# A change to a kernel

A Trainium2 kernel in Tile. Each change is traced through the code before it is run; then its result is given, and at the end why.

## The inputs

From the reference program:

~~~python
D_MODEL = 1024
BATCH = 1
SEQ = 1024
DEPTH = 1
PLE_DIM = 256
MIX_WIDTH = D_MODEL
ATTN_WIDTH = MIX_WIDTH // 2
SGU_WIDTH = MIX_WIDTH - ATTN_WIDTH
HEAD_DIM = 64
N_ATTN_HEADS = ATTN_WIDTH // HEAD_DIM
N_SGU_GROUPS = 4
SGU_GROUP_DIM = SGU_WIDTH // N_SGU_GROUPS
SGU_CHUNK = 128
DILATION_PAIRS = ((128, 1), (512, 4), (2048, 16))
QBLK = 128
D_FF = ((8 * D_MODEL + 3 * 256 - 1) // (3 * 256)) * 256
PROJ_COLS = 3 * ATTN_WIDTH + 2 * SGU_WIDTH
EPS = 1e-6
NEG = -1e30
kernel_name = "hybrid_dilated_attn_gmlp_block"
_drawn_inputs = setup_inputs
def setup_inputs(seed: int = 0) -> dict:
    key = jax.random.key(seed)
    ks = jax.random.split(key, 20)
    f32 = jnp.float32
    def nrm(k, shape, scale):
        return jax.random.normal(k, shape, f32) * scale
    def gain(k, shape):
        return 1.0 + 0.05 * jax.random.normal(k, shape, f32)
    L = DEPTH
    return {
        "x": jax.random.normal(ks[0], (BATCH, SEQ, D_MODEL), f32),
        "p": jax.random.normal(ks[1], (DEPTH, BATCH, SEQ, PLE_DIM), f32),
        "ln_pre_mix": gain(ks[2], (L, D_MODEL)),
        "w_in": nrm(ks[3], (L, D_MODEL, PROJ_COLS), D_MODEL ** -0.5),
        "sgu_ln_g": gain(ks[4], (L, SGU_GROUP_DIM)),
        "sgu_ln_b": nrm(ks[5], (L, SGU_GROUP_DIM), 0.02),
        "w_spatial": nrm(ks[6], (L, N_SGU_GROUPS, SGU_CHUNK, SGU_CHUNK), SGU_CHUNK ** -0.5),
        "b_spatial": gain(ks[7], (L, N_SGU_GROUPS, SGU_CHUNK)),
        "attn_out_norm": gain(ks[8], (L, ATTN_WIDTH)),
        "sgu_out_norm": gain(ks[9], (L, SGU_WIDTH)),
        "w_out": nrm(ks[10], (L, MIX_WIDTH, D_MODEL), MIX_WIDTH ** -0.5),
        "ln_post_mix": gain(ks[11], (L, D_MODEL)),
        "ln_pre_ffn": gain(ks[12], (L, D_MODEL)),
        "w_gate_up": nrm(ks[13], (L, D_MODEL, 2 * D_FF), D_MODEL ** -0.5),
        "w_down": nrm(ks[14], (L, D_FF, D_MODEL), D_FF ** -0.5),
        "ln_post_ffn": gain(ks[15], (L, D_MODEL)),
        "w_pe_gate": nrm(ks[16], (L, D_MODEL, D_MODEL), D_MODEL ** -0.5),
        "b_pe_gate": nrm(ks[17], (L, D_MODEL), 0.02),
        "w_pe_proj": nrm(ks[18], (L, PLE_DIM, D_MODEL), PLE_DIM ** -0.5),
    }
def setup_inputs(seed=0):
    import zlib
    import numpy as np
    out = dict(_drawn_inputs(seed))
    spreads = {}
    factors = {'sgu_ln_g': 15.116, 'sgu_ln_b': 30.38, 'b_pe_gate': 29.152, 'b_spatial': 4.555}
    for name, (base, spread) in spreads.items():
        noise = np.random.default_rng([zlib.crc32(name.encode()), seed]).standard_normal(out[name].shape)
        drawn = base * np.exp(spread * noise) if base else spread * noise
        out[name] = __import__('jax').numpy.asarray(drawn.astype(out[name].dtype))
    for name, factor in factors.items():
        out[name] = (out[name] * factor).astype(out[name].dtype)
    return out
~~~

## The kernel

This version passes the check below. Lines that stand in the diff are not repeated here, as marked.

~~~python
# ... lines 1 to 3 stand in the diff
import concourse.tile as tile
from concourse import mybir
from concourse._compat import with_exitstack
F32 = mybir.dt.float32
F32R = mybir.dt.float32r
AF = mybir.ActivationFunctionType
ALU = mybir.AluOpType
PSUM = bass.MemoryType.PSUM
P = 128
S = 1024
D = 1024
NT = S // P
KT = D // P
H = 8
HD = 64
AW = 512
FF = 2816
PLE = 256
# ... lines 22 to 36 stand in the diff
        uid[0] += 1
        return f"{s}_{uid[0]}"
    def B(dt=F32, shape=(P, 2048)):
        return blk.tile(list(shape), dt, tag="b", name=nm("b"))
    def M(dt=F32, shape=(P, 1024)):
# ... lines 42 to 54 stand in the diff
        nc.vector.tensor_tensor(out=lo, in0=x, in1=f32(hi), op=ALU.subtract)
    def rows(w, k0, nk, c0, ncol):
        return w[k0 * P : (k0 + nk) * P, c0 : c0 + ncol].rearrange("(k p) n -> p k n", p=P)
    w_in, w_out, w_gu, w_dn = (a[n][0] for n in ("w_in", "w_out", "w_gate_up", "w_down"))
    w_pg, w_pp = a["w_pe_gate"][0], a["w_pe_proj"][0]
    def piece_a(w, c0, kk):
        return (4, [(rows(w, 4 * kk, 4, c0, 512), slice(0, 512))])
    def piece_2(w, c0, c1):
# ... lines 63 to 74 stand in the diff
        if g > 0:
# ... lines 76 to 105 stand in the diff
        nc.sync.dma_start(tile_ap, src.partition_broadcast(P))
    def rstd_from(ssq, n, count):
        r = T1(n)
        nc.gpsimd.tensor_scalar(
            out=r, in0=ssq, scalar1=1.0 / count, scalar2=EPS, op0=ALU.mult, op1=ALU.add
        )
        r2 = T1(n)
        nc.gpsimd.tensor_tensor(out=r2, in0=r, in1=mhalf[:, :n], op=ALU.pow)
        return r2
    def sumsq(x, junk):
        acc = T1()
        nc.scalar.activation(junk, x, AF.Square, accum_out=acc)
        return acc
    def norm_apply(dst, x, rstd, g):
        nc.vector.scalar_tensor_tensor(
            out=dst, in0=x, scalar=rstd, in1=g, op0=ALU.mult, op1=ALU.mult
        )
    def transpose_split(src, dst):
        for kk in range(src.shape[1] // 512):
            ps = PB((P, 4, P))
# ... lines 126 to 131 stand in the diff
    def mm3(ps, l, r, first, last):
# ... lines 133 to 214 stand in the diff
                op0=ALU.subtract, op1=ALU.mult,
# ... lines 216 to 494 stand in the diff
    dist = row + (S - P) - col
    count = sum(
# ... lines 497 to 506 stand in the diff
        'w_down', 'ln_post_ffn', 'w_pe_gate', 'b_pe_gate', 'w_pe_proj']
def kernel(**inputs):
    import concourse.bacc as bacc
    from concourse.bass_utils import run_bass_kernel_spmd
    nc = bacc.Bacc("TRN2", target_bir_lowering=False, num_devices=1, dynamic_dma_scratch_size=1024)
    arrays, aps = {}, {}
    given = {n: np.ascontiguousarray(inputs[n]) for n in _INS}
    given.update(shape_constants())
    for name, v in given.items():
        arrays[f"in_{name}"] = v
        aps[name] = nc.dram_tensor(f"in_{name}", v.shape, mybir.dt.from_np(v.dtype), kind="ExternalInput").ap()
    out = nc.dram_tensor("out_0", (1, S, D), F32, kind="ExternalOutput").ap()
    with tile.TileContext(nc) as tc:
        hybrid_block(tc, aps, out)
    r = run_bass_kernel_spmd(nc, [arrays], core_ids=[0])
    return r.results[0]["out_0"]
~~~

## The check

Each version is built for the chip and then run in the instruction-level simulator with its race detector on. The run must end, and the outputs must be finite and agree with the reference within bounds. A version can fail by a data race, a semaphore race, a deadlock, NaN or inf, wrong values, a read of memory that it has not written, or a refusal by the build. The simulator fills memory that was never written with NaN and refuses most reads of bytes that still belong to an earlier tile. Tile gives a tile its slot at its first write; tiles of one tag take their slots in the order in which the code first writes them, while other ready work may be reordered; a deadlock over slots is found when the kernel is built. The race detector takes semaphore waits and drains, with what follows from them, as order. Queue order serves between TensorE's matmuls and transposes, except in the row-tile case below; on another engine it does not order a compute instruction's write after an earlier compute instruction's read, whatever the distance. It also counts as data races, when nothing orders them, two engines on one PSUM bank and 32-partition quadrant, reads included; two matmuls from different row tiles of one tiling mode into one bank and quadrant; and two Pool instructions in which different Q7 cores both read or both write the same 16 partitions, the cores being counted from each operand's start partition. A wait on an engine's compute instruction covers its earlier compute instructions. Most reads of SBUF or PSUM bytes last written under another tensor's name are refused, padding included.

## Change 1, to the kernel above

~~~diff
--- before.py
+++ after.py
@@ -1,3 +1,4 @@
+import heapq
 from contextlib import ExitStack
 import numpy as np
 import concourse.bass as bass
@@ -22,15 +23,35 @@
 EPS = 1e-6
 NEG = -1e30
 DILATIONS = ((128, 1), (512, 4), (2048, 16))
+class Weave:
+    def __init__(self):
+        self.now, self.seq, self.heap = 0.0, 0, []
+    def add(self, us):
+        self.now += us
+    def go(self, gen, after=0.0):
+        self.seq += 1
+        heapq.heappush(self.heap, (self.now + after, self.seq, gen))
+    def pump(self):
+        while self.heap and self.heap[0][0] <= self.now:
+            _, _, gen = heapq.heappop(self.heap)
+            wait = next(gen, None)
+            if wait is not None:
+                self.go(gen, wait)
+    def tick(self, us):
+        self.now += us
+        self.pump()
+    def need(self, ready):
+        while not ready():
+            self.now = max(self.now, self.heap[0][0])
+            self.pump()
 @with_exitstack
 def hybrid_block(ctx: ExitStack, tc, a, out):
     nc = tc.nc
-    blk = ctx.enter_context(tc.tile_pool(name="blk", bufs=21))
-    mid = ctx.enter_context(tc.tile_pool(name="mid", bufs=6))
-    sml = ctx.enter_context(tc.tile_pool(name="sml", bufs=4))
-    gpool = ctx.enter_context(tc.tile_pool(name="gpool", bufs=3))
+    blk = ctx.enter_context(tc.tile_pool(name="blk", bufs=18))
+    mid = ctx.enter_context(tc.tile_pool(name="mid", bufs=13))
+    sml = ctx.enter_context(tc.tile_pool(name="sml", bufs=9))
     cst = ctx.enter_context(tc.tile_pool(name="cst", bufs=1))
-    tiny = ctx.enter_context(tc.tile_pool(name="tiny", bufs=8))
+    tiny = ctx.enter_context(tc.tile_pool(name="tiny", bufs=24))
     psp = ctx.enter_context(tc.tile_pool(name="psp", bufs=8, space=PSUM))
     uid = [0]
     def nm(s):
@@ -42,13 +63,11 @@
         return mid.tile(list(shape), dt, tag="m", name=nm("m"))
     def SM(dt=F32, shape=(P, 512)):
         return sml.tile(list(shape), dt, tag="s", name=nm("s"))
-    def G(src):
-        g = gpool.tile([P, 1024], F32, tag="g", name=nm("g"))
-        return g
     def PB(shape=(P, 512)):
         return psp.tile(list(shape), F32, tag="p", name=nm("p"))
     def T1(n=1):
         return tiny.tile([P, 8], F32, tag="t", name=nm("t"))[:, :n]
+    W = Weave()
     def f32(ap):
         return ap.bitcast(F32)
     def split_lo(lo, x, hi):
@@ -63,12 +82,12 @@
         return (8, [(rows(w, 0, 8, c0, P), slice(0, P)), (rows(w, 0, 8, c1, P), slice(P, 2 * P))])
     def piece_r(w, k0):
         return (2, [(rows(w, k0, 2, 0, 1024), slice(0, 1024))])
+    NG = FF // P // 2
     pieces = []
-    for c0 in (2048, 1536, 1024):
+    for c0 in (1024, 2048, 1536):
         pieces += [piece_a(w_in, c0, kk) for kk in range(2)]
     pieces += [piece_2(w_in, p * P, AW + p * P) for p in range(4)]
-    pieces += [piece_a(w_out, nh * 512, kk) for nh in range(2) for kk in range(2)]
-    NG = FF // P // 2
+    pieces += [piece_a(w_out, nh * 512, kk) for kk in (1, 0) for nh in range(2)]
     for g in range(NG + 1):
         if g < NG:
             pieces += [piece_2(w_gu, n * P, FF + n * P) for n in (2 * g, 2 * g + 1)]
@@ -76,30 +95,41 @@
             pieces.append(piece_r(w_dn, 2 * (g - 1)))
     pieces.append(piece_r(w_pp, 0))
     pieces += [piece_a(w_pg, nh * 512, kk) for nh in range(2) for kk in range(2)]
-    ready = []
-    nextp = [0]
-    def load_piece():
-        k, parts = pieces[nextp[0]]
-        nextp[0] += 1
-        w = 2048 // k
-        raw, hi, lo = B(), B(F32R), B(F32R)
-        rv = raw.rearrange("p (k n) -> p k n", k=k)
-        for src, cols in parts:
-            nc.sync.dma_start(rv[:, :, cols], src)
-        for c in range(2):
-            cs = slice(1024 * c, 1024 * (c + 1))
-            nc.scalar.copy(hi[:, cs], raw[:, cs])
-            split_lo(lo[:, cs], raw[:, cs], hi[:, cs])
-        ready.append(tuple(t.rearrange("p (k n) -> p k n", k=k) for t in (hi, lo)))
-    def ahead(n):
-        while nextp[0] < len(pieces) and len(ready) < n:
-            load_piece()
-    def take(n=1, look=2):
-        ahead(n + look)
-        got = [ready.pop(0) for _ in range(n)]
-        return got if n > 1 else got[0]
+    class Stream:
+        def __init__(self):
+            self.loaded, self.taken, self.ready = 0, 0, {}
+        def load(self, delay=8.0):
+            i = self.loaded
+            self.loaded += 1
+            k, parts = pieces[i]
+            raw = B()
+            rv = raw.rearrange("p (k n) -> p k n", k=k)
+            for src, cols in parts:
+                nc.sync.dma_start(rv[:, :, cols], src)
+            W.go(self.split(i, raw, k), delay)
+        def split(self, i, raw, k):
+            hi, lo = B(F32R), B(F32R)
+            for c in range(4):
+                cs = slice(512 * c, 512 * (c + 1))
+                nc.scalar.copy(hi[:, cs], raw[:, cs])
+                split_lo(lo[:, cs], raw[:, cs], hi[:, cs])
+                if c < 3:
+                    yield 1.0
+            self.ready[i] = tuple(t.rearrange("p (k n) -> p k n", k=k) for t in (hi, lo))
+        def ahead(self, n, delay=8.0):
+            while self.loaded < min(len(pieces), self.taken + n):
+                self.load(delay)
+        def take(self, n=1, look=1):
+            self.ahead(n + look)
+            got = []
+            for _ in range(n):
+                W.need(lambda: self.taken in self.ready)
+                got.append(self.ready.pop(self.taken))
+                self.taken += 1
+            return got if n > 1 else got[0]
+    stream = Stream()
     ident = cst.tile([P, P], F32, name="ident")
-    stat = cst.tile([P, 64], F32, name="stat")
+    fold = cst.tile([P, HD], F32, name="fold")
     mhalf = cst.tile([P, 8], F32, name="mhalf")
     nc.vector.memset(mhalf, -0.5)
     def bcast(tile_ap, src):
@@ -126,6 +156,7 @@
             for j in range(4):
                 c = (4 * kk + j) * P
                 nc.tensor.transpose(ps[:, j, :], src[:, c : c + P], ident)
+            W.add(0.43)
             hi, lo = dst(kk)
             nc.scalar.copy(hi, ps)
             split_lo(lo, ps, hi)
@@ -133,82 +164,114 @@
         nc.tensor.matmul(ps, l[0], r[0], start=first, stop=False)
         nc.tensor.matmul(ps, l[0], r[1], start=False, stop=False)
         nc.tensor.matmul(ps, l[1], r[0], start=False, stop=last)
+    def gemm(ps, terms):
+        for i, (l, r) in enumerate(terms):
+            mm3(ps, l, r, i == 0, i == len(terms) - 1)
+            W.add(0.648)
+            if i % 4 == 3 and i < len(terms) - 1:
+                W.pump()
     class Feat:
         def __init__(self):
-            self.t = {}
+            self.t, self.done = {}, set()
         def tiles(self, half, kk):
             if (half, kk) not in self.t:
                 self.t[half, kk] = tuple(B(F32R, (P, 4, 512)) for _ in range(2))
             return self.t[half, kk]
-        def dst(self, t):
+        def fill(self, t, src):
             c = (t % 4) * P
-            return lambda kk: tuple(x[:, :, c : c + P] for x in self.tiles(t // 4, kk))
+            transpose_split(src, lambda kk: tuple(x[:, :, c : c + P] for x in self.tiles(t // 4, kk)))
+            self.done.add(t)
+        def need(self, *ts):
+            W.need(lambda: all(t in self.done for t in ts))
         def tok(self, t, k):
             c = (t % 4) * P
             return tuple(x[:, k % 4, c : c + P] for x in self.tiles(t // 4, k // 4))
         def wide(self, half, k):
             return tuple(x[:, k % 4, :] for x in self.tiles(half, k // 4))
+    def tok_terms(feat, t, wp):
+        return [
+            (feat.tok(t, k), (wp[k // 4][0][:, k % 4, :], wp[k // 4][1][:, k % 4, :]))
+            for k in range(KT)
+        ]
+    def feat_terms(feat, half, wp, c):
+        return [((wp[0][:, k, c], wp[1][:, k, c]), feat.wide(half, k)) for k in range(KT)]
     x = a["x"][0]
-    g_pre = G(None)
-    nc.sync.dma_start(ident, a["c_ident"])
-    bcast(g_pre, a["ln_pre_mix"][0])
     aT = Feat()
-    def x_tile(t):
-        xt = M()
-        nc.sync.dma_start(xt, x[t * P : (t + 1) * P, :])
+    g_pre = M()
+    xts = {}
+    def x_load(t):
+        xts[t] = M()
+        nc.sync.dma_start(xts[t], x[t * P : (t + 1) * P, :])
+    def x_chain(t):
+        xt = xts.pop(t)
         xn = M()
         rstd = rstd_from(sumsq(xt, xn), 1, D)
         norm_apply(xn, xt, rstd, g_pre)
-        transpose_split(xn, aT.dst(t))
+        yield 3.0
+        aT.fill(t, xn)
+    x_load(0)
+    nc.sync.dma_start(ident, a["c_ident"])
+    bcast(g_pre, a["ln_pre_mix"][0])
+    stream.load(3.0)
+    x_load(1)
+    stream.load(6.0)
+    for t in range(2, 5):
+        x_load(t)
+    for t in range(NT):
+        if t < 5:
+            W.go(x_chain(t), 0.0 if t < 2 else 4.0 * (t - 1))
     lng = cst.tile([P, P], F32, name="lng")
     lnb = cst.tile([P, P], F32, name="lnb")
     bsp = cst.tile([P, 4], F32, name="bsp")
     wsp = cst.tile([P, 4, P], F32, name="wsp")
     wmT = cst.tile([P, 4, P], F32, name="wmT")
+    brow = cst.tile([4, P], F32, name="brow")
+    nc.sync.dma_start(fold, a["c_fold"])
+    bcast(lng, a["sgu_ln_g"][0])
+    bcast(lnb, a["sgu_ln_b"][0])
+    nc.sync.dma_start(brow, a["b_spatial"][0])
+    nc.sync.dma_start(wsp, a["w_spatial"][0].rearrange("g i j -> i g j"))
     def spatial_weights():
-        bcast(lng, a["sgu_ln_g"][0])
-        bcast(lnb, a["sgu_ln_b"][0])
-        nc.sync.dma_start(bsp, a["b_spatial"][0].rearrange("g i -> i g"))
-        nc.sync.dma_start(wsp, a["w_spatial"][0].rearrange("g i j -> i g j"))
         for g in range(4):
             nc.gpsimd.affine_select(
                 out=wsp[:, g, :], in_=wsp[:, g, :], compare_op=ALU.is_ge, fill=0.0,
                 base=0, pattern=[[-1, P]], channel_multiplier=1,
             )
+        yield 4.0
         ps = PB((P, 4, P))
         for g in range(4):
             nc.tensor.transpose(ps[:, g, :], wsp[:, g, :], ident)
         nc.vector.tensor_copy(wmT, ps)
-    def gemm_tok(ps, feat, t, wp, n0=0, n1=512):
-        for k in range(KT):
-            hi, lo = wp[k // 4]
-            mm3(ps, feat.tok(t, k), (hi[:, k % 4, n0:n1], lo[:, k % 4, n0:n1]), k == 0, k == KT - 1)
-    zn = [None, None]
-    us = [None, None]
-    x_tile(0)
-    ahead(1)
-    x_tile(1)
-    ahead(2)
-    wz = take(2, 0)
-    spatial_weights()
+        pb = PB()[:, :4]
+        nc.tensor.transpose(pb, brow, ident[:4, :4])
+        nc.vector.tensor_copy(bsp, pb)
+        W.add(0.5)
+    W.go(spatial_weights(), 20.0)
+    vd = tc.dram_tile([S, AW], F32, name="vd")
+    sgud = tc.dram_tile([S, AW], F32, name="sgud")
+    wv = stream.take(2, 1)
     for t in range(NT):
-        if t + 2 < NT:
-            x_tile(t + 2)
-        if t == 4:
-            ahead(1)
-        if t % 4 == 0:
-            zn[t // 4] = B(F32, (P, 4, 4, P))
-        z = zn[t // 4][:, t % 4]
+        aT.need(t)
+        if t + 5 < NT:
+            x_load(t + 5)
+            W.go(x_chain(t + 5), 8.0)
         ps = PB()
-        gemm_tok(ps, aT, t, wz)
-        nc.scalar.activation(z.rearrange("p g c -> p (g c)"), ps, AF.Gelu_apprx_tanh)
-        st = SM(F32, (P, 4, 8))
-        for g in range(4):
-            nc.vector.bn_stats(st[:, g, :6], z[:, g, :])
+        gemm(ps, tok_terms(aT, t, wv))
+        v = SM()
+        nc.scalar.copy(v, ps)
+        nc.sync.dma_start(vd[t * P : (t + 1) * P, :], v)
+        if t >= 3:
+            stream.ahead(2 + (t - 3) // 2)
+        W.pump()
+    def z_chain(t, z):
+        st = T1(8), T1(8), T1(8), T1(8)
         mv = T1(8).rearrange("p (g c) -> p g c", c=2)
         for g in range(4):
-            nc.vector.bn_aggr(mv[:, g, :], st[:, g, :6])
+            nc.vector.bn_stats(st[g][:, :6], z[:, g, :])
+        for g in range(4):
+            nc.vector.bn_aggr(mv[:, g, :], st[g][:, :6])
         rs = rstd_from(mv[:, :, 1], 4, 1.0)
+        yield 2.0
         for g in range(4):
             nc.vector.tensor_scalar(
                 out=z[:, g, :], in0=z[:, g, :], scalar1=mv[:, g, 0:1], scalar2=rs[:, g : g + 1],
@@ -216,279 +279,376 @@
             )
         nc.vector.tensor_tensor(out=z, in0=z, in1=lng.unsqueeze(1).to_broadcast([P, 4, P]), op=ALU.mult)
         nc.vector.tensor_tensor(out=z, in0=z, in1=lnb.unsqueeze(1).to_broadcast([P, 4, P]), op=ALU.add)
-    wu = take(2, 1)
+    def mix_chain(t, z, u):
+        ps = PB((P, 4, P))
+        for g in range(4):
+            nc.tensor.matmul(ps[:, g, :], wmT[:, g, :], z[:, g, :], start=True, stop=True)
+        W.add(0.9)
+        for g in range(4):
+            ug = u[:, g * P : (g + 1) * P]
+            nc.vector.scalar_tensor_tensor(
+                out=ug, in0=ps[:, g, :], scalar=bsp[:, g : g + 1], in1=ug, op0=ALU.add, op1=ALU.mult
+            )
+        nc.sync.dma_start(sgud[t * P : (t + 1) * P, :], u)
+        return
+        yield
+    wz = stream.take(2, 2)
+    wu = stream.take(2, 1)
     for t in range(NT):
-        if t % 4 == 0:
-            us[t // 4] = B(F32, (P, 4, 512))
+        z = SM(F32, (P, 4, P))
         ps = PB()
-        gemm_tok(ps, aT, t, wu)
-        nc.scalar.activation(us[t // 4][:, t % 4, :], ps, AF.Gelu_apprx_tanh)
-    wv = take(2, 1)
-    vs = [None, None]
-    for t in range(NT):
-        if t % 4 == 0:
-            vs[t // 4] = B(F32, (P, 4, 512))
+        gemm(ps, tok_terms(aT, t, wz))
+        nc.scalar.activation(z.rearrange("p g c -> p (g c)"), ps, AF.Gelu_apprx_tanh)
+        W.go(z_chain(t, z), 0.5)
         ps = PB()
-        gemm_tok(ps, aT, t, wv)
-        nc.scalar.copy(vs[t // 4][:, t % 4, :], ps)
-    for half in range(2):
-        for g in range(4):
-            ps = PB((P, 4, P))
-            nc.tensor.matmul(ps, wmT[:, g, :], zn[half][:, :, g, :], start=True, stop=True)
-            ug = us[half][:, :, g * P : (g + 1) * P]
-            nc.vector.scalar_tensor_tensor(
-                out=ug, in0=ps, scalar=bsp[:, g : g + 1], in1=ug, op0=ALU.add, op1=ALU.mult
+        u = SM()
+        gemm(ps, tok_terms(aT, t, wu))
+        nc.scalar.activation(u, ps, AF.Gelu_apprx_tanh)
+        W.go(mix_chain(t, z, u), 3.0)
+        W.pump()
+    qk = {}
+    def project_qk(pr):
+        wp = stream.take(1, 1 if pr < 3 else 2)
+        hi, lo = B(F32R, (P, 2, 1024)), B(F32R, (P, 2, 1024))
+        for half in range(2):
+            cs = slice(half * 512, (half + 1) * 512)
+            for n in range(2):
+                ps = PB()
+                gemm(ps, feat_terms(aT, half, wp, slice(n * P, (n + 1) * P)))
+                sc = HD**-0.5 if n == 0 else 1.0
+                nc.scalar.mul(hi[:, n, cs], ps, sc)
+                nc.vector.scalar_tensor_tensor(
+                    out=lo[:, n, cs], in0=ps, scalar=sc, in1=f32(hi[:, n, cs]),
+                    op0=ALU.mult, op1=ALU.subtract,
+                )
+                W.pump()
+        qk[pr] = (hi, lo)
+    att = [B(F32, (P, 4, AW)) for _ in range(2)]
+    den = cst.tile([P, H, NT], F32, name="den")
+    rden = cst.tile([P, H, NT], F32, name="rden")
+    nc.vector.memset(den, 0.0)
+    units_left = {t: 4 for t in range(4)}
+    after_block = {}
+    pairs_out = {}
+    def unit(pr, hh, Pq, vhl, bias):
+        h = 2 * pr + hh
+        qh, ql = qk[pr]
+        r = slice(hh * HD, (hh + 1) * HD)
+        es = []
+        for i in (2 * Pq, 2 * Pq + 1):
+            n = P * (i + 1)
+            e = M()
+            qs = slice(i * P, (i + 1) * P)
+            prev = None
+            for c0 in range(0, n, 512):
+                c1 = min(n, c0 + 512)
+                ps = PB()[:, : c1 - c0]
+                nc.tensor.matmul(ps, qh[r, 0, qs], qh[r, 1, c0:c1], start=True, stop=False)
+                nc.tensor.matmul(ps, qh[r, 0, qs], ql[r, 1, c0:c1], start=False, stop=False)
+                nc.tensor.matmul(ps, ql[r, 0, qs], qh[r, 1, c0:c1], start=False, stop=True)
+                W.add(3 * max(0.1, 0.216 * (c1 - c0) / 512))
+                m = T1()
+                o = (7 - i) * P
+                nc.vector.tensor_tensor_reduce(
+                    out=e[:, c0:c1], in0=ps, in1=bias[:, o + c0 : o + c1], scale=-1.0,
+                    scalar=3.0e38 if prev is None else prev, op0=ALU.add, op1=ALU.min, accum_out=m,
+                )
+                prev = m
+            nc.scalar.activation(
+                e[:, :n], e[:, :n], AF.Exp, bias=prev, scale=-1.0, accum_out=den[:, h, i : i + 1]
             )
-    qk = []
-    for pr in range(4):
-        hi, lo = take(1, 2 if pr < 2 else 1)
-        t = B(F32, (P, 2, 1024))
-        qk.append(t)
-        for n in range(2):
-            for half in range(2):
-                ps = PB()
-                for k in range(KT):
-                    c = slice(n * P, (n + 1) * P)
-                    mm3(ps, (hi[:, k, c], lo[:, k, c]), aT.wide(half, k), k == 0, k == KT - 1)
-                nc.scalar.mul(t[:, n, half * 512 : (half + 1) * 512], ps, HD**-0.5 if n == 0 else 1.0)
-    dist, logc = G(None), G(None)
-    nc.sync.dma_start(dist, a["c_dist"])
-    nc.sync.dma_start(logc, a["c_logc"])
-    den = cst.tile([P, NT, H, 2], F32, name="den")
-    nc.vector.memset(den, 0.0)
-    att = [B(F32, (P, 4, 512)) for _ in range(2)]
-    for pr in range(4):
-        qh, ql = B(F32R, (P, 2, 1024)), B(F32R, (P, 2, 1024))
-        for n in range(2):
-            nc.scalar.copy(qh[:, n], qk[pr][:, n])
-            split_lo(ql[:, n], qk[pr][:, n], qh[:, n])
-        vhl, bias = [], []
-        for hh in range(2):
-            h = 2 * pr + hh
-            v = M(F32R, (P, 8, P))
-            for half in range(2):
-                src = vs[half][:, :, h * HD : (h + 1) * HD]
-                hi = v[:, 4 * half : 4 * half + 4, 0:HD]
-                nc.scalar.copy(hi, src)
-                split_lo(v[:, 4 * half : 4 * half + 4, HD:], src, hi)
-            vhl.append(v)
-            b = M()
-            nc.vector.scalar_tensor_tensor(
-                out=b, in0=dist, scalar=-(2.0 ** -(h + 1)), in1=logc, op0=ALU.mult, op1=ALU.add
+            es.append(e)
+            yield 0.3
+        yield 3.0
+        nj = 2 * Pq + 2
+        po = PB()[:, :256]
+        todo = []
+        def av():
+            b, eh, el = todo.pop(0)
+            for jj in range(2):
+                j = 2 * b + jj
+                lone = j == nj - 1
+                for s, ee in ((0, eh), (1, el)):
+                    nc.tensor.matmul(
+                        po[:, P:] if lone else po, vhl[:, j, :],
+                        ee[:, jj, :P] if lone else ee[:, jj, :],
+                        start=(j == 0 and s == 0), stop=(lone and s == 1),
+                    )
+                    W.add(0.107)
+        for b in range(nj // 2):
+            ps = PB((P, 2, 256))
+            for jj in range(2):
+                j = 2 * b + jj
+                lone = j == nj - 1
+                for ii in range(1 if lone else 0, 2):
+                    c = (ii if not lone else 0) * P
+                    nc.tensor.transpose(ps[:, jj, c : c + P], es[ii][:, j * P : (j + 1) * P], ident)
+            W.add(0.4)
+            w = 512 if b < nj // 2 - 1 else 384
+            fl = lambda z: z.rearrange("p a b -> p (a b)")[:, :w]
+            eh, el = SM(F32R, (P, 2, 256)), SM(F32R, (P, 2, 256))
+            nc.scalar.copy(fl(eh), fl(ps))
+            split_lo(fl(el), fl(ps), fl(eh))
+            todo.append((b, eh, el))
+            yield 0.8
+            if len(todo) > 1:
+                av()
+        yield 1.0
+        av()
+        oT = M()[:, :256]
+        nc.scalar.copy(oT, po)
+        yield 1.0
+        if (pr, Pq) not in pairs_out:
+            pairs_out[pr, Pq] = PB((P, 2, 2, HD))
+        pt = pairs_out[pr, Pq]
+        for ii in range(2):
+            nc.tensor.matmul(pt[:, ii, hh, :], oT[:, ii * P : (ii + 1) * P], fold, start=True, stop=True)
+        W.add(0.3)
+        t0 = 2 * Pq
+        nc.vector.reciprocal(rden[:, h, t0 : t0 + 2], den[:, h, t0 : t0 + 2])
+        dst = att[t0 // 4][:, t0 % 4 : t0 % 4 + 2, h * HD : (h + 1) * HD]
+        nc.vector.tensor_tensor(
+            out=dst, in0=pt[:, :, hh, :],
+            in1=rden[:, h, t0 : t0 + 2].unsqueeze(2).to_broadcast([P, 2, HD]), op=ALU.mult,
+        )
+        done_units.add((pr, hh, Pq))
+        if h == H - 1:
+            after_block[Pq]()
+    done_units = set()
+    def attention(ratio):
+        for pr in range(4):
+            while pr not in qk:
+                yield 1.0
+            v = M(F32, (P, 8, P))
+            nc.sync.dma_start(
+                v, vd[:, pr * P : (pr + 1) * P].rearrange("(j p) c -> p j c", p=P)
             )
-            bias.append(b)
-        for Pq in range(4):
-            oT = SM(F32, (P, 2, 256))
+            biases, vhls = [], []
             for hh in range(2):
-                h = 2 * pr + hh
-                r = slice(hh * HD, (hh + 1) * HD)
-                es = []
-                for i in (2 * Pq, 2 * Pq + 1):
-                    n = P * (i + 1)
-                    e = M()
-                    qs = slice(i * P, (i + 1) * P)
-                    prev = None
-                    for c0 in range(0, n, 512):
-                        c1 = min(n, c0 + 512)
-                        ps = PB()[:, : c1 - c0]
-                        nc.tensor.matmul(ps, qh[r, 0, qs], qh[r, 1, c0:c1], start=True, stop=False)
-                        nc.tensor.matmul(ps, qh[r, 0, qs], ql[r, 1, c0:c1], start=False, stop=False)
-                        nc.tensor.matmul(ps, ql[r, 0, qs], qh[r, 1, c0:c1], start=False, stop=True)
-                        m = T1()
-                        o = (7 - i) * P
-                        nc.vector.tensor_tensor_reduce(
-                            out=e[:, c0:c1], in0=ps, in1=bias[hh][:, o + c0 : o + c1], scale=-1.0,
-                            scalar=3.0e38 if prev is None else prev, op0=ALU.add, op1=ALU.min, accum_out=m,
-                        )
-                        prev = m
-                    nc.scalar.activation(
-                        e[:, :n], e[:, :n], AF.Exp, bias=prev, scale=-1.0, accum_out=den[:, i, h, 0:1]
-                    )
-                    es.append(e)
-                nj = 2 * Pq + 2
-                eh, el = B(F32R, (P, 8, 256)), B(F32R, (P, 8, 256))
-                for b in range(nj // 2):
-                    ps = PB((P, 2, 256))
-                    for jj in range(2):
-                        j = 2 * b + jj
-                        lone = j == nj - 1
-                        for ii in range(1 if lone else 0, 2):
-                            c = (ii if not lone else 0) * P
-                            nc.tensor.transpose(ps[:, jj, c : c + P], es[ii][:, j * P : (j + 1) * P], ident)
-                    w = 512 if b < nj // 2 - 1 else 384
-                    fl = lambda z: z.rearrange("p a b -> p (a b)")[:, :w]
-                    dh, dl = eh[:, 2 * b : 2 * b + 2, :], el[:, 2 * b : 2 * b + 2, :]
-                    nc.scalar.copy(fl(dh), fl(ps))
-                    split_lo(fl(dl), fl(ps), fl(dh))
-                po = PB()[:, :256]
-                for j in range(nj):
-                    lone = j == nj - 1
-                    for s, ee in ((0, eh), (1, el)):
-                        nc.tensor.matmul(
-                            po[:, P:] if lone else po, vhl[hh][:, j, :],
-                            ee[:, j, :P] if lone else ee[:, j, :],
-                            start=(j == 0 and s == 0), stop=(lone and s == 1),
-                        )
-                nc.scalar.copy(oT[:, hh, :], po)
-            pt = PB((P, 2, 2, P))
+                b = M()
+                nc.sync.dma_start(b, a["c_bias"][2 * pr + hh])
+                biases.append(b)
+            yield 5.0
             for hh in range(2):
-                for ii in range(2):
-                    nc.tensor.transpose(pt[:, hh, ii, :], oT[:, hh, ii * P : (ii + 1) * P], ident)
-            tmp = SM(F32, (P, 512))[:, :256].rearrange("p (h i c) -> p h i c", h=2, i=2)
-            nc.scalar.copy(tmp, pt[:, :, :, HD:])
-            t0 = 2 * Pq
-            dst = att[t0 // 4][:, t0 % 4 : t0 % 4 + 2, 2 * pr * HD : (2 * pr + 2) * HD]
-            dst = dst.rearrange("p i (h c) -> p h i c", h=2)
-            nc.vector.tensor_tensor(out=dst, in0=pt[:, :, :, :HD], in1=tmp, op=ALU.add)
-    g_out, g_post, g_ffn = G(None), G(None), G(None)
+                vhl = M(F32R, (P, 8, P))
+                src = v[:, :, hh * HD : (hh + 1) * HD]
+                nc.scalar.copy(vhl[:, :, 0:HD], src)
+                split_lo(vhl[:, :, HD:], src, vhl[:, :, 0:HD])
+                vhls.append(vhl)
+            for Pq in range(4):
+                for hh in range(2):
+                    W.go(unit(pr, hh, Pq, vhls[hh], biases[hh]))
+                    yield ratio * (0.9 + 1.35 * Pq)
+    project_qk(0)
+    W.go(attention(1.8))
+    for pr in range(1, 4):
+        project_qk(pr)
+    g_out, g_post, g_ffn = M(), M(), M()
     bcast(g_out[:, :AW], a["attn_out_norm"][0])
     bcast(g_out[:, AW:], a["sgu_out_norm"][0])
+    h1d = tc.dram_tile([S, D], F32, name="h1d")
+    fT = Feat()
+    gs, ga = {}, {}
+    def group_chain(t, v, c, dst):
+        xn = SM()
+        rstd = rstd_from(sumsq(v, xn), 1, AW)
+        norm_apply(xn, v, rstd, g_out[:, c])
+        yield 3.0
+        hl = M(F32R, (P, 2, 4, P))
+        transpose_split(xn, lambda kk: (hl[:, 0], hl[:, 1]))
+        dst[t] = hl
+    def sgu_chain(t):
+        u = SM()
+        nc.sync.dma_start(u, sgud[t * P : (t + 1) * P, :])
+        yield 4.0
+        yield from group_chain(t, u, slice(AW, D), gs)
+    def half_terms(hl, wp):
+        return [((hl[:, 0, k], hl[:, 1, k]), (wp[0][:, k, :], wp[1][:, k, :])) for k in range(4)]
+    def attn_done(Pq):
+        def run():
+            for t in (2 * Pq, 2 * Pq + 1):
+                W.go(group_chain(t, att[t // 4][:, t % 4, :], slice(0, AW), ga), 0.5 + (t % 2))
+        return run
+    for Pq in range(4):
+        after_block[Pq] = attn_done(Pq)
+    W.go(sgu_chain(0))
+    W.go(sgu_chain(1))
+    part = [B(F32, (P, 2, D)) for _ in range(4)]
+    ws = stream.take(2, 1)
+    for t in range(NT):
+        W.need(lambda: t in gs)
+        if t + 2 < NT:
+            W.go(sgu_chain(t + 2))
+        hl = gs.pop(t)
+        for nh in range(2):
+            ps = PB()
+            gemm(ps, half_terms(hl, ws[nh]))
+            nc.scalar.copy(part[t // 2][:, t % 2, nh * 512 : (nh + 1) * 512], ps)
+            W.pump()
     bcast(g_post, a["ln_post_mix"][0])
     bcast(g_ffn, a["ln_pre_ffn"][0])
-    rden = cst.tile([P, NT, H], F32, name="rden")
-    h1d = tc.dram_tile([S, D], F32, name="h1d")
-    fT = Feat()
-    wo = take(4, 0)
-    gt = {}
-    def groups(t):
-        nc.vector.reciprocal(rden[:, t], den[:, t, :, 0])
-        av = att[t // 4][:, t % 4, :].rearrange("p (h c) -> p h c", h=H)
-        nc.vector.tensor_tensor(
-            out=av, in0=av, in1=rden[:, t].unsqueeze(2).to_broadcast([P, H, HD]), op=ALU.mult
-        )
-        src = M()
-        for i, v in enumerate((att[t // 4][:, t % 4, :], us[t // 4][:, t % 4, :])):
-            c = slice(i * AW, (i + 1) * AW)
-            rstd = rstd_from(sumsq(v, src[:, c]), 1, AW)
-            norm_apply(src[:, c], v, rstd, g_out[:, c])
-        gh, gl = M(F32R, (P, 8, P)), M(F32R, (P, 8, P))
-        transpose_split(src, lambda kk: (gh[:, 4 * kk : 4 * kk + 4], gl[:, 4 * kk : 4 * kk + 4]))
-        gt[t] = (gh, gl)
-    def project(t):
-        gh, gl = gt.pop(t)
+    def h_chain(t, xt):
+        m = part[t // 2][:, t % 2, :]
+        f = M()
+        rstd = rstd_from(sumsq(m, f), 1, D)
+        norm_apply(m, m, rstd, g_post)
+        nc.vector.tensor_tensor(out=m, in0=m, in1=xt, op=ALU.add)
+        nc.sync.dma_start(h1d[t * P : (t + 1) * P, :], m)
+        yield 3.0
+        rstd = rstd_from(sumsq(m, f), 1, D)
+        norm_apply(f, m, rstd, g_ffn)
+        yield 3.5
+        fT.fill(t, f)
+    wa = stream.take(2, 1)
+    for t in range(NT):
+        W.need(lambda: t in ga)
+        hl = ga.pop(t)
         xt = M()
         nc.sync.dma_start(xt, x[t * P : (t + 1) * P, :])
-        pss = []
-        h1 = M()
-        acc = T1(2)
         for nh in range(2):
             ps = PB()
-            for k in range(KT):
-                hi, lo = wo[2 * nh + k // 4]
-                mm3(ps, (gh[:, k], gl[:, k]), (hi[:, k % 4], lo[:, k % 4]), k == 0, k == KT - 1)
-            nc.scalar.activation(
-                h1[:, nh * 512 : (nh + 1) * 512], ps, AF.Square, accum_out=acc[:, nh : nh + 1]
-            )
-            pss.append(ps)
-        ssq = T1()
-        nc.gpsimd.tensor_tensor(out=ssq, in0=acc[:, 0:1], in1=acc[:, 1:2], op=ALU.add)
-        rstd = rstd_from(ssq, 1, D)
-        for nh in range(2):
-            c = slice(nh * 512, (nh + 1) * 512)
-            norm_apply(h1[:, c], pss[nh], rstd, g_post[:, c])
-        nc.vector.tensor_tensor(out=h1, in0=h1, in1=xt, op=ALU.add)
-        nc.sync.dma_start(h1d[t * P : (t + 1) * P, :], h1)
-        f = xt
-        rstd = rstd_from(sumsq(h1, f), 1, D)
-        norm_apply(f, h1, rstd, g_ffn)
-        transpose_split(f, fT.dst(t))
-    groups(0)
-    for t in range(NT):
-        if t + 1 < NT:
-            groups(t + 1)
-        project(t)
-    acc_t = [B(F32, (P, 2, 1024)) for _ in range(4)]
+            gemm(ps, half_terms(hl, wa[nh]))
+            dst = part[t // 2][:, t % 2, nh * 512 : (nh + 1) * 512]
+            nc.vector.tensor_tensor(out=dst, in0=ps, in1=dst, op=ALU.add)
+            W.pump()
+        W.go(h_chain(t, xt), 0.5)
+    acc_t = [None] * NT
     ys = {}
-    def gate_up(g):
-        yh, yl = B(F32R, (P, 2, 1024)), B(F32R, (P, 2, 1024))
-        ys[g] = (yh, yl)
-        for n in range(2):
-            hi, lo = take(1, 2)
-            for half in range(2):
-                pg, pu = PB(), PB()
-                for m, ps in ((0, pg), (1, pu)):
-                    c = slice(m * P, (m + 1) * P)
-                    for k in range(KT):
-                        mm3(ps, (hi[:, k, c], lo[:, k, c]), fT.wide(half, k), k == 0, k == KT - 1)
-                cs = slice(half * 512, (half + 1) * 512)
+    def gate_up_unit(g, n, half, wp):
+        yh, yl = ys[g]
+        pg, pu = PB(), PB()
+        for m, ps in ((0, pg), (1, pu)):
+            gemm(ps, feat_terms(fT, half, wp, slice(m * P, (m + 1) * P)))
+            if m == 0:
                 sg = SM()
                 nc.scalar.activation(sg, pg, AF.Silu)
-                y = SM()
-                nc.vector.tensor_tensor(out=y, in0=pu, in1=sg, op=ALU.mult)
-                nc.scalar.copy(yh[:, n, cs], y)
-                split_lo(yl[:, n, cs], y, yh[:, n, cs])
-    def down(g, after=None):
+            W.pump()
+        cs = slice(half * 512, (half + 1) * 512)
+        y = SM()
+        nc.vector.tensor_tensor(out=y, in0=pu, in1=sg, op=ALU.mult)
+        nc.scalar.copy(yh[:, n, cs], y)
+        split_lo(yl[:, n, cs], y, yh[:, n, cs])
+    def gate_up(g):
+        ys[g] = B(F32R, (P, 2, 1024)), B(F32R, (P, 2, 1024))
+        if g == 0:
+            wp = stream.take(2, 1)
+            for half in range(2):
+                fT.need(*range(4 * half, 4 * half + 4))
+                for n in range(2):
+                    gate_up_unit(g, n, half, wp[n])
+        else:
+            for n in range(2):
+                wp = stream.take(1, 2)
+                for half in range(2):
+                    gate_up_unit(g, n, half, wp)
+    def down(g):
         yh, yl = ys.pop(g)
-        hi, lo = take(1, 2 if g < NG - 1 else 0)
+        hi, lo = stream.take(1, 2)
         for t in range(NT):
             ts = slice(t * P, (t + 1) * P)
+            if g == 0:
+                acc_t[t] = M()
             for nh in range(2):
                 cs = slice(nh * 512, (nh + 1) * 512)
                 ps = PB()
-                for k in range(2):
-                    mm3(ps, (yh[:, k, ts], yl[:, k, ts]), (hi[:, k, cs], lo[:, k, cs]), k == 0, k == 1)
-                dst = acc_t[t // 2][:, t % 2, cs]
+                gemm(ps, [((yh[:, k, ts], yl[:, k, ts]), (hi[:, k, cs], lo[:, k, cs])) for k in range(2)])
+                dst = acc_t[t][:, cs]
                 if g == 0:
                     nc.vector.tensor_copy(dst, ps)
                 else:
                     nc.vector.tensor_tensor(out=dst, in0=ps, in1=dst, op=ALU.add)
+                W.pump()
+            if g == NG - 1:
+                W.go(ffn_out(t), 0.5)
+    p = a["p"][0][0]
+    h2s = {}
+    embedded = [0]
+    gains = []
+    def ffn_out(t):
+        y = acc_t[t]
+        g_pf = gains[0]
+        h1 = M()
+        nc.sync.dma_start(h1, h1d[t * P : (t + 1) * P, :])
+        junk = M()
+        rstd = rstd_from(sumsq(y, junk), 1, D)
+        norm_apply(y, y, rstd, g_pf)
+        nc.vector.tensor_tensor(out=y, in0=y, in1=h1, op=ALU.add)
+        yield 5.0
+        while t > embedded[0] + 2:
+            yield 1.0
+        hT = B(F32R, (P, 2, 8, P))
+        transpose_split(y, lambda kk: (hT[:, 0, 4 * kk : 4 * kk + 4], hT[:, 1, 4 * kk : 4 * kk + 4]))
+        h2s[t] = (y, hT)
+    def embed_prep():
+        for src in ("ln_post_ffn", "b_pe_gate"):
+            g = M()
+            bcast(g, a[src][0])
+            gains.append(g)
+    pT = []
+    def p_chain():
+        pT.extend(B(F32R, (P, 2, 1024)) for _ in range(2))
+        for t in range(0, NT, 2):
+            pt = SM()
+            nc.sync.dma_start(
+                pt.rearrange("p (t c) -> p t c", t=2),
+                p[t * P : (t + 2) * P, :].rearrange("(t p) c -> p t c", p=P),
+            )
+            yield 5.0
+            ps = PB((P, 4, P))
+            for tt in range(2):
+                for k in range(2):
+                    c = tt * PLE + k * P
+                    nc.tensor.transpose(ps[:, 2 * k + tt, :], pt[:, c : c + P], ident)
+            W.add(0.43)
+            hi, lo = (x[:, :, t * P : (t + 2) * P].rearrange("p k (t c) -> p k t c", t=2) for x in pT)
+            pv = ps.rearrange("p (k t) c -> p k t c", k=2)
+            nc.scalar.copy(hi, pv)
+            split_lo(lo, pv, hi)
     for g in range(NG + 1):
         if g < NG:
             gate_up(g)
+        if g == NG - 1:
+            embed_prep()
+        if g == NG:
+            W.go(p_chain())
         if g > 0:
             down(g - 1)
-    g_pf, b_pe = G(None), G(None)
-    bcast(g_pf, a["ln_post_ffn"][0])
-    bcast(b_pe, a["b_pe_gate"][0])
-    p = a["p"][0][0]
-    pT = tuple(B(F32R, (P, 2, 1024)) for _ in range(2))
-    for t in range(0, NT, 2):
-        ps = PB((P, 4, P))
-        for tt in range(2):
-            pt = SM()[:, :PLE]
-            nc.sync.dma_start(pt, p[(t + tt) * P : (t + tt + 1) * P, :])
-            for k in range(2):
-                nc.tensor.transpose(ps[:, 2 * k + tt, :], pt[:, k * P : (k + 1) * P], ident)
-        hi, lo = (x[:, :, t * P : (t + 2) * P].rearrange("p k (t c) -> p k t c", t=2) for x in pT)
-        pv = ps.rearrange("p (k t) c -> p k t c", k=2)
-        nc.scalar.copy(hi, pv)
-        split_lo(lo, pv, hi)
-    wpp = take(1, 0)
-    wpg = take(4, 0)
-    h2s = {}
-    def finish_ffn(t):
-        y = acc_t[t // 2][:, t % 2, :]
-        h1 = M()
-        nc.sync.dma_start(h1, h1d[t * P : (t + 1) * P, :])
-        h2 = M()
-        rstd = rstd_from(sumsq(y, h2), 1, D)
-        norm_apply(h2, y, rstd, g_pf)
-        nc.vector.tensor_tensor(out=h2, in0=h2, in1=h1, op=ALU.add)
-        hT = B(F32R, (P, 2, 8, P))
-        transpose_split(h2, lambda kk: (hT[:, 0, 4 * kk : 4 * kk + 4], hT[:, 1, 4 * kk : 4 * kk + 4]))
-        h2s[t] = (h2, hT)
-    def embed(t):
-        h2, hT = h2s.pop(t)
+    wpp = stream.take(1, 1)
+    pps = {}
+    for t in range(NT):
         ts = slice(t * P, (t + 1) * P)
+        if t % 2 == 0:
+            pps[t // 2] = B(F32, (P, 2, D))
         for nh in range(2):
             cs = slice(nh * 512, (nh + 1) * 512)
-            pg, pp = PB(), PB()
-            for k in range(KT):
-                hi, lo = wpg[2 * nh + k // 4]
-                mm3(pg, (hT[:, 0, k], hT[:, 1, k]), (hi[:, k % 4], lo[:, k % 4]), k == 0, k == KT - 1)
-            for k in range(2):
-                mm3(pp, (pT[0][:, k, ts], pT[1][:, k, ts]), (wpp[0][:, k, cs], wpp[1][:, k, cs]), k == 0, k == 1)
+            ps = PB()
+            gemm(ps, [((pT[0][:, k, ts], pT[1][:, k, ts]), (wpp[0][:, k, cs], wpp[1][:, k, cs])) for k in range(2)])
+            nc.scalar.copy(pps[t // 2][:, t % 2, cs], ps)
+            W.pump()
+        stream.ahead(min(4, 1 + t // 2))
+    wpg = stream.take(4, 0)
+    b_pe = gains[1]
+    for t in range(NT):
+        W.need(lambda: t in h2s)
+        h2, hT = h2s[t]
+        ts = slice(t * P, (t + 1) * P)
+        pp = pps[t // 2][:, t % 2, :]
+        for nh in range(2):
+            cs = slice(nh * 512, (nh + 1) * 512)
+            ps = PB()
+            gemm(ps, [
+                ((hT[:, 0, k], hT[:, 1, k]),
+                 (wpg[2 * nh + k // 4][0][:, k % 4, :], wpg[2 * nh + k // 4][1][:, k % 4, :]))
+                for k in range(KT)
+            ])
             gate = SM()
-            nc.vector.tensor_tensor(out=gate, in0=pg, in1=b_pe[:, cs], op=ALU.add)
+            nc.vector.tensor_tensor(out=gate, in0=ps, in1=b_pe[:, cs], op=ALU.add)
             nc.scalar.activation(gate, gate, AF.Sigmoid)
-            nc.vector.tensor_tensor(out=gate, in0=pp, in1=gate, op=ALU.mult)
-            nc.vector.tensor_tensor(out=h2[:, cs], in0=h2[:, cs], in1=gate, op=ALU.add)
-        nc.sync.dma_start(out[0][ts, :], h2)
-    finish_ffn(0)
-    for t in range(NT):
-        if t + 1 < NT:
-            finish_ffn(t + 1)
-        embed(t)
+            nc.vector.tensor_tensor(out=gate, in0=pp[:, cs], in1=gate, op=ALU.mult)
+            nc.vector.tensor_tensor(out=gate, in0=gate, in1=h2[:, cs], op=ALU.add)
+            nc.sync.dma_start(out[0][ts, cs], gate)
+            W.pump()
+        embedded[0] = t + 1
 def shape_constants():
     row = np.arange(P)[:, None]
     col = np.arange(S)[None, :]
@@ -497,10 +657,11 @@
         ((dist >= 0) & (dist % d == 0) & (dist <= w)).astype(np.int64) for w, d in DILATIONS
     )
     logc = np.where(count > 0, np.log(np.maximum(count, 1)), NEG)
+    slopes = 2.0 ** -(np.arange(H) + 1.0)
     return {
         "c_ident": np.eye(P, dtype=np.float32),
-        "c_dist": dist.astype(np.float32),
-        "c_logc": logc.astype(np.float32),
+        "c_fold": np.tile(np.eye(HD), (2, 1)).astype(np.float32),
+        "c_bias": (logc - slopes[:, None, None] * dist).astype(np.float32),
     }
 _INS = ['x', 'p', 'ln_pre_mix', 'w_in', 'sgu_ln_g', 'sgu_ln_b', 'w_spatial', 'b_spatial',
         'attn_out_norm', 'sgu_out_norm', 'w_out', 'ln_post_mix', 'ln_pre_ffn', 'w_gate_up',
~~~

### Trace

**Step 1. The hunks.**
- Pools: `blk` 21→18, `mid` 6→13, `sml` 4→9, `tiny` 8→24, and `gpool` goes. `Weave` orders how generator bodies are emitted.
- Weights: `Stream` loads a raw tile and splits it later. The order of `pieces` becomes v, z, u, and w_out goes kk=1 then kk=0.
- `gemm` calls `W.pump()` inside accumulation groups. `Feat` gains `done` and `need`.
- v goes through DRAM tile `vd`, and the SGU result through `sgud`. `bsp` comes from a PE transpose of `brow`.
- Attention becomes generators `unit` and `attention`, with `fold` replacing transpose plus add. `den` changes layout.
- The w_out product is split in two through `part`. FFN accumulators become M tiles. The embed stage uses `pps` and `hT`.
- Constants become `c_fold` and `c_bias`.

**Step 2. SBUF bytes.** `blk` 18·8192=147456, `mid` 13·4096=53248, `sml` 9·2048=18432, `tiny` 24·32=768. `cst`: 512+256+32+512+512+32+2048+2048+512+256+256=6976. The sum is 226880. The active size is 229376; less the kernel's `dynamic_dma_scratch_size=1024` it is 228352. It fits by about 1,300 bytes. PSUM stays at 8 banks.

**Step 3. Weights against their use.** `pieces` starts with c0=1024 (v), 2048 (z), 1536 (u), and the takes are `wv`, `wz`, `wu`. w_out gives (kk=1; nh 0,1), then (kk=0; nh 0,1). `ws` multiplies SGU rows 512..1023, `wa` attention rows. g=0 supplies two gate/up pieces and g=1 two plus down 0; `gate_up(0)`, `gate_up(1)`, `down(0)` take them in that order.

**Step 4. Could a body be emitted before its producer?** For z: `z_chain` is queued at +0.5 and runs at the pump inside the u gemm (+2.59). Its second half is due 2.0 later, about +4.6. `mix_chain` is queued at the end of u (+5.18) plus 3.0. Added time moves both, so z is finished first. `spatial_weights` is due at 20 and then 4 later. The v loop alone adds 8·5.18=41, so `wmT` and `bsp` precede the first mix.

**Step 5. pT has no `need`.** `p_chain` starts before `down(10)`, which adds 16·1.296=20.7. Its chunks come about 5 to 6.5 apart, so the last lands near 27. The embed product for t=6 comes more than 12 after its loop starts, and chunk 0 is long present. Each chunk is emitted before its reader.

**Step 6. Does `after_block` fire early?** It fires when h=7 ends. Units of one Pq have equal numbers of yields, and the heap keys are (time, seq), so hh=0 stays ahead of hh=1 at each step, and earlier pairs start earlier. All eight heads of the block are in `att`. The callbacks are set after `project_qk(3)`, while pair 3 cannot start before `qk[3]` exists and a later pump.

**Step 7. Accumulation groups with other work inside.** A pump between terms emits matmuls into other `PB()` tiles, each its own bank. The PSUM page says `first_mm` clears only the bank it targets, so a half-built sum survives. In `pt`, four single matmuls with `start=True` share a bank at disjoint columns. None accumulates, and clearing bits leaves data. DVE reads hh=0 while PE later writes hh=1 of the same tile; both accesses are to one tile, whose bank-level dependencies order them.

**Step 8. The fold.** `vhl` has hi in columns 0..63 and lo in 64..127, so `oT` rows carry both. `fold` is two stacked identities of 64, so `oT.T @ fold` is hi+lo. For Pq=0, nj=2: jj=1 is lone, `w`=384, and `eh[:, 1, :128]` is written before it is read. For Pq=3, b=3 has the same form. `po` starts full width at j=0, so `po[:, P:]` accumulates onto written columns.

**Step 9. Values.** `lo` = ps·sc − hi matches the scaled split. `c_bias` equals logc − 2^-(h+1)·dist, the old on-chip bias. att is scaled by `rden[:, h, t0:t0+2]`, from the same tiles' `den`. Output is pp·sigmoid + h2. No factor is lost.

**Step 10. Operands.** `brow` [4,128] with `ident[:4,:4]` gives [128,4], legal. `scalar_tensor_tensor` takes one PSUM input. GpSimd touches only SBUF. `vd` and `sgud` are tracked DRAM tiles like `h1d`; all their writes are emitted before their reads.

**Step 11. Slots of tag b.** z/u phase: aT 8, `wz` 4, `wu` 4, raw and hi of piece 6 make 18, so its lo waits. `wz` frees after gemms that need no further b tile: a stall, not a cycle. Project 3: aT 8, qk0..2 6, wp 2, att 2 fill 18. The raws wait for qk0, whose units need no new b tile once `att[1]` exists. qk3's evacuation may wait too, yet its four gemms need only four banks, after which aT frees 8. The remaining doubt is PSUM then: units hold `po` and `pairs_out` as well, and the exact interleave is not fully countable here.
w_out phase: att 2, qk3 2, part 4, wa 4, piece 14 2, fT 4 =18. Gate loop: fT 8, ys 4, wp 2, one look-ahead 2, raw and hi =18; its lo waits for wp, which frees from PE work alone. Embed: pps 4, wpg 8, hT 3 =15, `embedded[0] + 2` capping hT.

**Step 12. Tags m and s.** At a pair change: bias 2, vhl 2, new v and bias 3, es 4 to 6; new `vhl` may wait. es tiles free after transposes that need only SM and PSUM. FFN end: acc 8, gains 2, h1 and junk 2 =12; the next chain waits for the current one. A unit holds at most four SM tiles. Four units each stuck with one pair would jam nine slots, but launches spaced by `ratio * (0.9 + 1.35 * Pq)` keep about two or three in that phase.

**Step 13. Weighing.** No wrong value, unwritten read or illegal operand was found. The riskiest new access is the unguarded read of `pT`, closed by `W.go(p_chain())` standing before `down(g - 1)`. The largest remaining risk is a slot cycle among interleaved units. The forecast is a pass, with deadlock the main alternative.

Verdict before the run: it passes the check (chance of passing: 75 in 100).

### Result

The version passed the check.

## Why change 1 passed

A near version deadlocked:

~~~text
DeadlockException: Deadlock detected!
Tile b_1135_5414 (needed by I-5422, InstTensorCopy from kernel.py::557) is waiting for a slot of tag 'b' of pool 'blk' (bufs=18); all of that tag's slots are held by b_1004_4521, b_1005_4522, b_1007_4530, b_1008_4531, b_1047_4736, b_1048_4737, b_1050_4745, b_1051_4746, b_1067_4817, b_1068_4818, b_1102_5114, b_1103_5115, b_1111_5177, b_1112_5178, b_1122_5308, b_1123_5309, b_1129_5378, b_1130_5381.
[cut]
~~~

From that version to this one:

~~~diff
--- before.py
+++ after.py
@@ -513,5 +513,5 @@
             W.pump()
         W.go(h_chain(t, xt), 0.5)
-    acc_t = [None] * 4
+    acc_t = [None] * NT
     ys = {}
     def gate_up_unit(g, n, half, wp):
@@ -547,11 +547,11 @@
         for t in range(NT):
             ts = slice(t * P, (t + 1) * P)
-            if g == 0 and t % 2 == 0:
-                acc_t[t // 2] = B(F32, (P, 2, 1024))
+            if g == 0:
+                acc_t[t] = M()
             for nh in range(2):
                 cs = slice(nh * 512, (nh + 1) * 512)
                 ps = PB()
                 gemm(ps, [((yh[:, k, ts], yl[:, k, ts]), (hi[:, k, cs], lo[:, k, cs])) for k in range(2)])
-                dst = acc_t[t // 2][:, t % 2, cs]
+                dst = acc_t[t][:, cs]
                 if g == 0:
                     nc.vector.tensor_copy(dst, ps)
@@ -563,7 +563,8 @@
     p = a["p"][0][0]
     h2s = {}
+    embedded = [0]
     gains = []
     def ffn_out(t):
-        y = acc_t[t // 2][:, t % 2, :]
+        y = acc_t[t]
         g_pf = gains[0]
         h1 = M()
@@ -573,7 +574,7 @@
         norm_apply(y, y, rstd, g_pf)
         nc.vector.tensor_tensor(out=y, in0=y, in1=h1, op=ALU.add)
-        while t > 1 and t - 2 not in h2s:
+        yield 5.0
+        while t > embedded[0] + 2:
             yield 1.0
-        yield 5.0
         hT = B(F32R, (P, 2, 8, P))
         transpose_split(y, lambda kk: (hT[:, 0, 4 * kk : 4 * kk + 4], hT[:, 1, 4 * kk : 4 * kk + 4]))
@@ -648,4 +649,5 @@
             nc.sync.dma_start(out[0][ts, cs], gate)
             W.pump()
+        embedded[0] = t + 1
 def shape_constants():
     row = np.arange(P)[:, None]
~~~

The deciding place is `down(0)` in tag `b`. At that point `fT` likely holds 8 tiles, `ys[0]` and `ys[1]` 4, the w_down piece 2, the split look-ahead gate piece 2 and the raw tile of the next gate piece 1, which makes 17. The tiles of `fT`, `ys[1]` and the look-ahead pieces wait for later gate-up or down work. `ys[0]` and the w_down piece free only as `down(0)` finishes.

The near version put the accumulators into that tag with `acc_t[t // 2] = B(F32, (P, 2, 1024))`. Its message has an InstTensorCopy, likely `nc.vector.tensor_copy(dst, ps)`, waiting for `b_1135_5414` while 18 named tiles hold every slot. The numbering suggests that the last holder, `b_1130_5381`, is `acc_t[0]` and the waiting tile is `acc_t[1]`: the four `ps` tiles of t=0 and t=1 take the names 1131 to 1134 between them. Later gate-up work needs new `ys` tiles of tag `b`, and those are first written behind the accumulator. The split look-ahead piece cannot free either, since the PSUM tiles of its gemms are first written behind those of `down(0)`, which wait for the accumulator, and the raw tile frees only after its own split, which needs two new `b` tiles behind the accumulator. Which name is which tile is likely; the message does not say.

In the passing version `acc_t[t] = M()` takes the accumulators out of tag `b`. Eight of them in `mid`, with two gains, `h1` and `junk`, make 12 of 13 slots. `down(0)` then needs no new `b` tile and drains. The deciding rule, slots given at first write in code order within a tag, comes from the check's statement. The message shows the waiting tile and the holders of every slot, and the build stops there, so nothing reaches a chip.

The trace in hindsight. Steps 11 and 12 decide it: the gate loop's 18 without accumulators, and "acc 8, gains 2, h1 and junk 2 =12". Neither says that accumulators in tag `b` would close the cycle. Step 13 names the `pT` read as the riskiest access and puts its slot-cycle risk among the interleaved attention units, not in `down(0)`.

Step 11's "=15" covers the last loop only. In the product loop before it `pT` and `wpp` add 4, a possible 19 demands for 18 slots; those four free without a new `b` tile.

Step 11's attention part ("not fully countable here") and step 12's "about two or three" rest on estimates. The pass settles both for the build. Step 2's spare bytes guess how the scratch is charged; the build accepted the total.

To carry over. When long-lived accumulators share a tag with weights loaded ahead, count that tag's holders at the accumulator's first write, and check that some holder can free without a later tile of the same tag.
